# A change to a kernel

A Trainium2 kernel in raw Bass. Each change is traced through the code before it is run; then its result is given, and at the end why.

## The inputs

From the reference program:

~~~python
D_MODEL = 2048
BATCH = 1
SEQ = 256
DEPTH = 1
HEAD_DIM = 128
ATTN_WIDTH = D_MODEL // 2
N_ATTN_HEADS = ATTN_WIDTH // HEAD_DIM
CONV_WIDTH = D_MODEL - ATTN_WIDTH
CONV_GROUPS = CONV_WIDTH // HEAD_DIM
CONV_KERNEL = 31
ROT_DIM = HEAD_DIM // 4
ROPE_THETA = 500000.0
MOBA_BLOCK = 256
MOBA_TOPK = 3
Q_CHUNK = 32
D_FF = 4 * D_MODEL
FFN_CONV_KERNEL = 3
IN_COLS = 3 * ATTN_WIDTH + 2 * CONV_WIDTH
EPS = 1e-5
kernel_name = "hymba_moba_conformer_convffn"
_drawn_inputs = setup_inputs
def setup_inputs(seed: int = 0) -> dict:
    key = jax.random.key(seed)
    ks = jax.random.split(key, 16)
    f32 = jnp.float32
    nrm = lambda k, shape, s: jax.random.normal(k, shape, f32) * s
    return {
        "x": nrm(ks[0], (BATCH, SEQ, D_MODEL), 1.0),
        "norm_mix_g": 1.0 + nrm(ks[1], (DEPTH, D_MODEL), 0.02),
        "w_in": nrm(ks[2], (DEPTH, D_MODEL, IN_COLS), D_MODEL ** -0.5),
        "attn_out_g": 1.0 + nrm(ks[3], (DEPTH, ATTN_WIDTH), 0.02),
        "conv_dw_w": nrm(ks[4], (DEPTH, CONV_KERNEL, CONV_WIDTH), CONV_KERNEL ** -0.5),
        "conv_dw_b": nrm(ks[5], (DEPTH, CONV_WIDTH), 0.02),
        "conv_ln_g": 1.0 + nrm(ks[6], (DEPTH, CONV_WIDTH), 0.02),
        "conv_ln_b": nrm(ks[7], (DEPTH, CONV_WIDTH), 0.02),
        "w_out": nrm(ks[8], (DEPTH, D_MODEL, D_MODEL), D_MODEL ** -0.5),
        "norm_ffn_g": 1.0 + nrm(ks[9], (DEPTH, D_MODEL), 0.02),
        "w_up": nrm(ks[10], (DEPTH, D_MODEL, 2 * D_FF), D_MODEL ** -0.5),
        "ffn_dw_w": nrm(ks[11], (DEPTH, FFN_CONV_KERNEL, 2 * D_FF), FFN_CONV_KERNEL ** -0.5),
        "ffn_dw_b": nrm(ks[12], (DEPTH, 2 * D_FF), 0.02),
        "w_down": nrm(ks[13], (DEPTH, D_FF, D_MODEL), D_FF ** -0.5),
        "norm_final_g": 1.0 + nrm(ks[14], (D_MODEL,), 0.02),
    }
def setup_inputs(seed=0):
    import zlib
    import numpy as np
    out = dict(_drawn_inputs(seed))
    spreads = {}
    factors = {'attn_out_g': 5.025,
     'conv_dw_b': 3.365,
     'conv_ln_g': 6.344,
     'conv_ln_b': 7.953,
     'norm_ffn_g': 4.559,
     'ffn_dw_b': 4.75,
     'norm_final_g': 2.778}
    for name, (base, spread) in spreads.items():
        noise = np.random.default_rng([zlib.crc32(name.encode()), seed]).standard_normal(out[name].shape)
        drawn = base * np.exp(spread * noise) if base else spread * noise
        out[name] = __import__('jax').numpy.asarray(drawn.astype(out[name].dtype))
    for name, factor in factors.items():
        out[name] = (out[name] * factor).astype(out[name].dtype)
    return out
~~~

## The kernel

This version passes the check below. Parts that the changes do not touch are left out, as marked.

~~~python
import concourse.bass as bass
from concourse import mybir
P = 128
D_MODEL = 2048
SEQ = 256
HEAD = 128
HEADS = 8
ROT = 32
D_FF = 8192
CONV_K = 31
EPS = 1e-5
NEG = -3.0e38
KC = D_MODEL // P
TT = SEQ // P
UNIT = 2048
SLAB = 2 * UNIT
RAWS = 4
HIS = 3
AHEAD = 3
CONV_TILES = 8
C_EARLY = 7
S_GLU = 2
S_V = S_GLU + C_EARLY
S_QK = S_V + 2
S_CLAST = S_QK + HEADS
S_OUT = S_CLAST + 1
S_FFN = S_OUT + 8
GROUPS = 8
GC = D_FF // P // GROUPS
G_SLABS = GC + 4
G_UNITS = 2 * G_SLABS
SLABS = S_FFN + GROUPS * G_SLABS
U_FFN = 2 * S_FFN
OUT_TILES = 2 * KC
TILES_IN = 2 * CONV_TILES + 2 * HEADS
T_FFN = TILES_IN + OUT_TILES
V_UNITS = 8
H_FFN = U_FFN - V_UNITS
def split_index(u):
    return u - V_UNITS // 2 if u < 2 * S_V else u - V_UNITS
C_MIX, C_FFN, C_ATT, C_CB, C_LG, C_LB, C_CW = 0, 16, 32, 40, 48, 56, 64
C_FW = C_CW + CONV_TILES * CONV_K
C_END = C_FW + 4 * 2 * (D_FF // P)
def first_tile(slab):
    return 2 * (slab - S_GLU) if slab < S_V else 2 * (slab - S_GLU - 2)
def build(nc, x_t, params, rope, final_g, slabs, out):
    f32, f32r = mybir.dt.float32, mybir.dt.float32r
    ALU = mybir.AluOpType
    ACT = mybir.ActivationFunctionType
    AX = mybir.AxisListType
    SCALE = float(HEAD) ** -0.5
    base = (nc.sbuf_base + 31) // 32 * 32
    def at(name, offset, shape, dt=f32):
        return nc.alloc_sbuf_tensor_at(name, shape, dt, offset=base + offset)
    HI = RAWS * SLAB * 4
    HX = HI + HIS * UNIT * 4
    MX = HX + KC * 512 * 4
    XT = MX + KC * 512 * 4
    X2 = XT + KC * SEQ * 4
    VV = X2 + TT * D_MODEL * 4
    QK = VV + TT * 1024 * 4
    PAR = QK + 2 * 512 * 4
    CS = PAR + (C_END * 4 + 31) // 32 * 32
    IDT = CS + 2 * SEQ * 4
    ONE = IDT + P * 4
    ROTM = ONE + P * 4
    COP = ROTM + ROT * 4
    SML = COP + 4 * SEQ * 4
    SIG = SML + 256
    raw = at("raw", 0, [P, RAWS, SLAB])
    w_lo = at("w_lo", 0, [P, RAWS, SLAB], f32r)
    w_hi = at("w_hi", HI, [P, HIS, UNIT], f32r)
    hx = at("hx", HX, [P, KC, 512], f32r)
    mixed = at("mixed", MX, [P, KC, 512], f32r)
    xn = at("xn", MX, [P, KC, SEQ])
    x_gain = at("x_gain", X2, [P, KC, SEQ])
    MXB = MX + HEADS * 512 * 4
    odd_taps = at("odd_taps", MXB, [P, SEQ])
    nrm = at("nrm", MXB + 1024, [P, 4, SEQ])
    conv = at("conv", MXB + 8192, [P, CONV_TILES, SEQ])
    x_res = at("x_res", XT, [P, KC, SEQ])
    glu = at("glu", X2, [P, CONV_TILES, SEQ + CONV_K - 1])
    o = X2 + CONV_TILES * (SEQ + CONV_K - 1) * 4
    scores = at("scores", o, [P, 384])
    probs = at("probs", o + 1536, [P, 384])
    rope_tmp = at("rope_tmp", o, [ROT, 2, SEQ])
    probs_t = at("probs_t", o + 3072, [P, 384])
    attn = at("attn", o + 4608, [P, SEQ])
    mask = at("mask", o + 5632, [P, 384])
    x2 = at("x2", X2, [P, TT, D_MODEL])
    v_tok = at("v_tok", VV, [P, TT, 1024])
    swish = at("swish", VV, [P, CONV_TILES, SEQ])
    sq = at("sq", VV, [P, 4, SEQ])
    sq_sum = at("sq_sum", VV + 4096, [P, 4, SEQ])
    junk = at("junk", VV, [P, 512])
    qk = at("qk", QK, [P, 2, 2, SEQ])
    par = at("par", PAR, [P, C_END])
    cs = at("cs", CS, [ROT, 2, SEQ])
    ident = at("ident", IDT, [P, P])
    ones = at("ones", ONE, [P, P])
    rotm = at("rotm", ROTM, [ROT, ROT])
    right_half = at("right_half", COP, [P, 4, SEQ])
    small = at("small", SML, [P, 64])
    sig = at("sig", SIG, [P, SEQ])
    act = at("act", MX, [P, GC, 512], f32r)
    PADW = SEQ + 8
    up = at("up", MXB, [P, 4, PADW])
    cv = at("cv", MXB + 4 * PADW * 4, [P, 4, SEQ])
    gate = at("gate", MXB + 4 * PADW * 4 + 4096, [P, SEQ])
    act32 = at("act32", MXB + 4 * PADW * 4 + 5120, [P, 2, SEQ])
    g_row = at("g_row", XT, [P, D_MODEL])
    negmax, L, ms, rL, t1, t2, r, f = (small[:, 2 * i:2 * i + 2] for i in range(8))
    mhalf = small[:, 16:18]
    eps = small[:, 18:19]
    ssq = small[:, 20:28]
    rs1, rs2 = small[:, 28:30], small[:, 30:32]
    v_ms, v_rs = small[:, 32:34], small[:, 34:36]
    bank = [nc.alloc_psum_tensor(f"bank{i}", [P, 512], f32) for i in range(8)]
    U, DB = bank[:4], bank[4:]
    names = ("gain_loaded consts_loaded g_loaded consts_ready hi_ready hi_used lo_ready unit_done "
             "half_copied half_added tile_freed squared sq_added sq_summed tok_summed v_ms_ready v_rs_ready mask_ready xg_ready var_ready root_ready xn_ready "
             "xhi_ready xlo_ready dve_chain glu_in sig_ready glu_ready conv_op v_ready "
             "qk_ready roped rope_done scores_done max_ready exp_done pt_done pt_copied pv_done pv_sq ms_ready factor_ready "
             "pow_done an_ready at_done ahi_ready alo_ready mean_done mean_out centered csq_done cvar_done y_ready "
             "swish_ready chi_ready clo_ready res_ready x2t_done x2_copied "
             "cv_ready gate_ready act_ready act_hi act_lo down_freed "
             "fin_in fin_sq fin_pow pad_ready last_tiles last_block final_dve final_act").split()
    S = {n: nc.alloc_semaphore(n) for n in names}
    slab_loaded = [nc.alloc_semaphore(f"slab_loaded{i}") for i in range(RAWS)]
    x_loaded = [nc.alloc_semaphore(f"x_loaded{i}") for i in range(4)]
    half_loaded = [nc.alloc_semaphore(f"half_loaded{i}") for i in range(4)]
    out_stored = [nc.alloc_semaphore(f"out_stored{i}") for i in range(4)]
    def slab_due(slab):
        return 16 * (slab // RAWS + (1 if slab % RAWS >= S_GLU else 0))
    def col(c, n=1):
        return par[:, c:c + n]
    def hi_unit(u):
        return w_hi[:, split_index(u) % HIS, :]
    def lo_unit(u):
        return w_lo[:, (u // 2) % RAWS, (u % 2) * UNIT:(u % 2 + 1) * UNIT]
    def raw_unit(u):
        return raw[:, (u // 2) % RAWS, (u % 2) * UNIT:(u % 2 + 1) * UNIT]
    CONSTS = 8
    with nc.Block() as block:
        @block.sync
        def _(sp):
            nq = KC // 4
            sp.dma_start(par[:, :C_CW], params[:, :C_CW]).then_inc(S["gain_loaded"], 16)
            for q in range(4):
                sp.dma_start(x_res[:, q * nq:(q + 1) * nq, :], x_t[:, q * nq:(q + 1) * nq, :])\
                    .then_inc(x_loaded[q], 16)
                half = slice((q % 2) * UNIT, (q % 2 + 1) * UNIT)
                sp.dma_start(raw[:, q // 2, half], slabs[q // 2, :, half]).then_inc(half_loaded[q], 16)
            for s in range(2, RAWS):
                sp.dma_start(raw[:, s, :], slabs[s, :, :]).then_inc(slab_loaded[s], 16)
                if s == 2:
                    sp.dma_start(par[:, C_CW:], params[:, C_CW:]).then_inc(S["consts_loaded"], 16)
                    sp.dma_start(cs[:, :, :], rope).then_inc(S["consts_loaded"], 16)
            with sp.Fori(1, SLABS // RAWS) as i:
                for s in range(RAWS):
                    src = slabs[bass.ds(i * RAWS + s, 1), :, :].rearrange("a p n -> p (a n)")
                    sp.wait_ge(S["unit_done"], i * (2 * RAWS) + (2 * s + 2 - 2 * RAWS))
                    sp.dma_start(raw[:, s, :], src).then_inc(slab_loaded[s], 16)
            sp.wait_ge(S["x2t_done"], 2)
            sp.dma_start(g_row[:, :], final_g).then_inc(S["g_loaded"], 16)
            for k in range(4):
                tk, half = k // 2, k % 2
                sp.wait_ge(S["final_dve" if half else "final_act"], tk + 1)
                sp.dma_start(out[tk * P:(tk + 1) * P, half * 1024:(half + 1) * 1024],
                             x2[:, tk, half * 1024:(half + 1) * 1024]).then_inc(out_stored[k], 16)
            for k in range(4):
                sp.wait_ge(out_stored[k], 16)
        @block.gpsimd
        def _(pool):
            c = [0]
            def link(ins):
                c[0] += 1
                ins.then_inc(S["consts_ready"], 1)
                pool.wait_ge(S["consts_ready"], c[0])
            nc.gpsimd.memset(ones[:, :], 1.0).then_inc(S["consts_ready"], 1)
            c[0] += 1
            link(nc.gpsimd.memset(ident[:, :], 0.0))
            link(nc.gpsimd.affine_select(out=ident[:, :], in_=ident[:, :], compare_op=ALU.not_equal, fill=1.0,
                                         base=0, pattern=[[-1, P]], channel_multiplier=1))
            link(nc.gpsimd.memset(rotm[:, :], 0.0))
            link(nc.gpsimd.affine_select(out=rotm[:, :], in_=rotm[:, :], compare_op=ALU.not_equal, fill=-1.0,
                                         base=-ROT // 2, pattern=[[-1, ROT]], channel_multiplier=1))
            link(nc.gpsimd.affine_select(out=rotm[:, :], in_=rotm[:, :], compare_op=ALU.not_equal, fill=1.0,
                                         base=ROT // 2, pattern=[[-1, ROT]], channel_multiplier=1))
            link(nc.gpsimd.memset(mhalf, -0.5))
            link(nc.gpsimd.memset(eps, EPS))
            assert c[0] == CONSTS
            pool.wait_ge(S["v_ms_ready"], 1)
            nc.gpsimd.tensor_tensor(v_rs, v_ms, mhalf, ALU.pow).then_inc(S["v_rs_ready"], 1)
            pool.wait_ge(S["unit_done"], 2 * S_GLU)
            nc.gpsimd.memset(mask[:, :], 0.0).then_inc(S["mask_ready"], 1)
            for n, b in enumerate((0, 2)):
                pool.wait_ge(S["mask_ready"], n + 1)
                nc.gpsimd.affine_select(out=mask[:, b * P:(b + 1) * P], in_=mask[:, b * P:(b + 1) * P],
                                        compare_op=ALU.is_ge, fill=NEG, base=0,
                                        pattern=[[-1, P]], channel_multiplier=1).then_inc(S["mask_ready"], 1)
            for h in range(HEADS):
                pool.wait_ge(S["ms_ready"], h + 1)
                nc.gpsimd.tensor_tensor(r, t2, mhalf, ALU.pow).then_inc(S["pow_done"], 1)
            for tk in range(TT):
                pool.wait_ge(S["fin_sq"], tk + 1)
                nc.gpsimd.tensor_tensor(rs2[:, tk:tk + 1], rs1[:, tk:tk + 1], mhalf[:, 0:1], ALU.pow)\
                    .then_inc(S["fin_pow"], 1)
        @block.scalar
        def _(a):
            nq = KC // 4
            def split_hi(u, slab_count=None, before=None):
                n = split_index(u)
                if slab_count is None:
                    slab_count, before = slab_due(u // 2), n - HIS + 1
                a.wait_ge(slab_loaded[(u // 2) % RAWS], slab_count)
                if n >= HIS:
                    a.wait_ge(S["hi_used"], before)
                    a.wait_ge(S["lo_ready"], before)
                nc.scalar.activation(hi_unit(u), raw_unit(u), ACT.Copy).then_inc(S["hi_ready"], 1)
            def copy_half(t, done, banks=U, of="unit_done"):
                a.wait_ge(S[of], done)
                nc.scalar.activation(right_half[:, t % 4, :], banks[t % 4][:, SEQ:], ACT.Copy)\
                    .then_inc(S["half_copied"], 1)
            def squares(q, n):
                if n >= 1:
                    a.wait_ge(S["sq_added"], n)
                nc.scalar.activation(sq[:, :, :], x_res[:, q * nq:(q + 1) * nq, :], ACT.Square)\
                    .then_inc(S["squared"], 1)
            def split_x(n):
                for q in range(4):
                    a.wait_ge(S["xn_ready"], 4 * n + q + 1)
                    nc.scalar.activation(hx[:, q * nq:(q + 1) * nq, 0:SEQ], xn[:, q * nq:(q + 1) * nq, :], ACT.Copy)\
                        .then_inc(S["xhi_ready"], 1)
            def root(n):
                a.wait_ge(S["var_ready"], n + 1)
                nc.scalar.activation(nrm[:, 1, :], nrm[:, 0, :], ACT.Sqrt).then_inc(S["root_ready"], 1)
            def times_gain(dst, q, gain):
                for c in range(q * nq, (q + 1) * nq):
                    last = nc.scalar.activation(dst[:, c, :], x_res[:, c, :], ACT.Copy, scale=col(gain + c))
                last.then_inc(S["xg_ready"], 1)
# ... lines 242 to 250 left out
            def copy_v(half, scales):
                a.wait_ge(S["unit_done"], 2 * (S_V + 2) if half else 2 * S_GLU)
                for tk in range(TT):
                    nc.scalar.activation(v_tok[:, tk, half * 512:(half + 1) * 512], DB[half * 2 + tk][:, :], ACT.Copy,
                                         scale=scales[tk]).then_inc(S["v_ready"], 1)
            a.wait_ge(S["v_rs_ready"], 1)
            copy_v(0, [v_rs[:, tk:tk + 1] for tk in range(TT)])
            def sigmoid(j):
                a.wait_ge(S["glu_in"], j + 1)
                nc.scalar.activation(sig[:, :], conv[:, j, :], ACT.Sigmoid).then_inc(S["sig_ready"], 1)
            def softmax_exp(h):
                a.wait_ge(S["max_ready"], h + 1)
                nc.scalar.activation(probs[:, 0:P], scores[:, 0:P], ACT.Exp, bias=negmax[:, 0:1],
                                     accum_out=L[:, 0:1])
                nc.scalar.activation(probs[:, P:384], scores[:, P:384], ACT.Exp, bias=negmax[:, 1:2],
                                     accum_out=L[:, 1:2]).then_inc(S["exp_done"], 1)
            def copy_pt(h):
                a.wait_ge(S["pt_done"], h + 1)
                nc.scalar.activation(probs_t[:, :], DB[1][:, 0:384], ACT.Copy).then_inc(S["pt_copied"], 1)
            def square_pv(h):
                a.wait_ge(S["pv_done"], h + 1)
                for i in range(TT):
                    last = nc.scalar.activation(probs[:, i * P:(i + 1) * P], DB[2][:, i * P:(i + 1) * P], ACT.Square,
                                                scale=float(HEAD) ** -0.5, accum_out=ms[:, i:i + 1])
                last.then_inc(S["pv_sq"], 1)
            def attn_scale(h):
                a.wait_ge(S["factor_ready"], h + 1)
                for i in range(TT):
                    nc.scalar.activation(attn[:, i * P:(i + 1) * P], DB[2][:, i * P:(i + 1) * P], ACT.Copy,
                                         scale=f[:, i:i + 1]).then_inc(S["an_ready"], 1)
            def attn_hi(h):
                a.wait_ge(S["at_done"], h + 1)
                nc.scalar.activation(mixed[:, h, 0:SEQ], DB[3][:, 0:SEQ], ACT.Copy, scale=col(C_ATT + h))\
                    .then_inc(S["ahi_ready"], 1)
            def pair(s, h, j=None):
                u, t = 2 * s, first_tile(s)
# ... lines 287 to 312 left out
            def swish_half(i):
                a.wait_ge(S["y_ready"], i + 1)
                for c in range(4 * i, 4 * i + 4):
                    nc.scalar.activation(swish[:, c, :], conv[:, c, :], ACT.Silu, scale=col(C_LG + c),
                                         bias=col(C_LB + c)).then_inc(S["swish_ready"], 1)
                a.wait_ge(S["swish_ready"], 4 * (i + 1))
                if i == 0:
                    a.wait_ge(S["y_ready"], 2)
                nc.scalar.activation(mixed[:, HEADS + 4 * i:HEADS + 4 * i + 4, 0:SEQ],
                                     swish[:, 4 * i:4 * i + 4, :], ACT.Copy).then_inc(S["chi_ready"], 1)
            for n in range(7):
# ... lines 324 to 331 left out
                if n == 2:
                    for i in range(2):
                        a.wait_ge(S["centered"], i + 1)
                        nc.scalar.activation(swish[:, 4 * i:4 * i + 4, :], conv[:, 4 * i:4 * i + 4, :],
                                             ACT.Square).then_inc(S["csq_done"], 1)
                if n == 3:
                    swish_half(1)
# ... lines 339 to 390 left out
            def block_squares(n, tk):
                a.wait_ge(S["down_freed"], 2 * (4 * (GROUPS - 1) + n) + tk + 1)
                if 2 * n + tk:
                    a.wait_ge(S["fin_in"], 2 * n + tk)
                nc.scalar.activation(junk[:, :], x2[:, tk, n * 512:(n + 1) * 512], ACT.Square,
                                     scale=float(D_MODEL) ** -0.5,
                                     accum_out=ssq[:, 4 * tk + n:4 * tk + n + 1]).then_inc(S["fin_in"], 1)
# ... lines 398 to 406 left out
        def _(v):
            chain = [0]
            def link(ins):
                chain[0] += 1
                ins.then_inc(S["dve_chain"], 1)
                v.wait_ge(S["dve_chain"], chain[0])
            def split_lo(u, ready=None):
                v.wait_ge(S["hi_ready"], split_index(u) + 1 if ready is None else ready)
                nc.vector.tensor_tensor(lo_unit(u), raw_unit(u), hi_unit(u).bitcast(f32), ALU.subtract)\
                    .then_inc(S["lo_ready"], 1)
            def add_halves(out_ap, t, copied=None):
                v.wait_ge(S["half_copied"], t + 1 if copied is None else copied)
                return nc.vector.tensor_tensor(out_ap, U[t % 4][:, 0:SEQ], right_half[:, t % 4, :], ALU.add)
            def add_squares(n, q):
                v.wait_ge(S["squared"], n + 1)
                nc.vector.tensor_reduce(sq_sum[:, q, :], sq[:, :, :].rearrange("p c t -> p t c"), axis=AX.X,
                                        op=ALU.add).then_inc(S["sq_added"], 1)
            def inverse_root(n, total, width):
                link(nc.vector.tensor_scalar(nrm[:, 0, :], total, 1.0 / width, EPS, ALU.mult, ALU.add))
                v.sem_inc(S["var_ready"], 1)
                v.wait_ge(S["root_ready"], n + 1)
                link(nc.vector.reciprocal(nrm[:, 2, :], nrm[:, 1, :]))
                link(nc.vector.scalar_tensor_tensor(nrm[:, 1, :], nrm[:, 2, :], -0.5, nrm[:, 2, :],
                                                    ALU.mult, ALU.mult))
                link(nc.vector.tensor_tensor(nrm[:, 1, :], nrm[:, 1, :], nrm[:, 0, :], ALU.mult))
                link(nc.vector.scalar_tensor_tensor(nrm[:, 3, :], nrm[:, 1, :], 1.5, nrm[:, 2, :],
                                                    ALU.add, ALU.mult))
            def norm_x(n, src):
                for q in range(4):
                    v.wait_ge(S["xg_ready"], 4 * n + q + 1)
                    nc.vector.tensor_tensor(xn[:, 4 * q:4 * q + 4, :], src[:, 4 * q:4 * q + 4, :],
                                            nrm[:, 3:4, :].to_broadcast([P, 4, SEQ]), ALU.mult)\
                        .then_inc(S["xn_ready"], 1)
                for q in range(4):
                    v.wait_ge(S["xhi_ready"], 4 * n + q + 1)
                    nc.vector.tensor_tensor(hx[:, 4 * q:4 * q + 4, SEQ:], xn[:, 4 * q:4 * q + 4, :],
                                            hx[:, 4 * q:4 * q + 4, 0:SEQ].bitcast(f32), ALU.subtract)\
                        .then_inc(S["xlo_ready"], 1)
# ... lines 445 to 449 left out
            v.wait_ge(S["tok_summed"], 1)
            nc.vector.tensor_scalar(v_ms, DB[3][:, 0:TT], 1.0 / D_MODEL, EPS, ALU.mult, ALU.add)\
                .then_inc(S["v_ms_ready"], 1)
            for u in range(2 * S_GLU, 2 * S_GLU + AHEAD):
# ... lines 454 to 458 left out
            OPS = CONV_K + 1
            def conv_ops(n, tiles=CONV_TILES):
                until = max(taps[0], min(taps[0] + n, tiles * OPS))
                for k in range(taps[0], until):
# ... lines 463 to 465 left out
                    if j == CONV_K:
                        v.wait_ge(S["conv_op"], k)
                        ins = nc.vector.tensor_tensor(conv[:, i, :], conv[:, i, :], odd_taps[:, :], ALU.add)
                    else:
                        acc = odd_taps[:, :] if j % 2 else conv[:, i, :]
                        win, w = glu[:, i, j:j + SEQ], col(C_CW + CONV_K * i + j)
                        if j == 0:
                            v.wait_ge(S["glu_ready"], i + 1)
                            v.wait_ge(S["pad_ready"], 1)
                            ins = nc.vector.tensor_scalar(acc, win, w, col(C_CB + i), ALU.mult, ALU.add)
                        elif j == 1:
                            ins = nc.vector.tensor_scalar(acc, win, w, None, ALU.mult)
                        else:
                            ins = nc.vector.scalar_tensor_tensor(acc, win, w, acc, ALU.mult, ALU.add)
                    ins.then_inc(S["conv_op"], 1)
                taps[0] = until
            CONV_GLU = (6, 7)
            CONV_QK = 9
            CONV_V = (30, 28)
            def glu_value(j, t):
                add_halves(glu[:, j, CONV_K - 1:], t).then_inc(S["tile_freed"], 1)
            def glu_gate_in(j, t):
                ins = add_halves(conv[:, j, :], t)
                ins.then_inc(S["tile_freed"], 1)
                v.wait_ge(S["tile_freed"], t + 1)
                v.sem_inc(S["glu_in"], 1)
            def glu_gate(j):
                v.wait_ge(S["sig_ready"], j + 1)
                nc.vector.tensor_tensor(glu[:, j, CONV_K - 1:], glu[:, j, CONV_K - 1:], sig[:, :], ALU.mult)\
                    .then_inc(S["glu_ready"], 1)
            def attn_mean_square(h):
                v.wait_ge(S["pv_sq"], h + 1)
                link(nc.vector.reciprocal(rL, L))
                link(nc.vector.tensor_tensor(t1, rL, rL, ALU.mult))
                link(nc.vector.tensor_tensor(t1, t1, ms, ALU.mult))
                nc.vector.tensor_scalar(t2, t1, EPS, None, ALU.add).then_inc(S["ms_ready"], 1)
            def attn_factor(h):
                v.wait_ge(S["pow_done"], h + 1)
                nc.vector.tensor_tensor(f, rL, r, ALU.mult).then_inc(S["factor_ready"], 1)
            def rope_rows(h):
                rows, by_cos = qk[0:ROT, h % 2, :, :], nrm[0:ROT, 0:2, :]
                v.wait_ge(S["tile_freed"], first_tile(S_QK + h) + 2)
                link(nc.vector.tensor_tensor(by_cos, rows, cs[:, 0:1, :].to_broadcast([ROT, 2, SEQ]), ALU.mult))
                v.wait_ge(S["rope_done"], h + 1)
                link(nc.vector.tensor_tensor(rope_tmp[:, :, :], DB[3][0:ROT, :].rearrange("p (a t) -> p a t", a=2),
                                             cs[:, 1:2, :].to_broadcast([ROT, 2, SEQ]), ALU.mult))
                nc.vector.tensor_tensor(rows, by_cos, rope_tmp[:, :, :], ALU.add).then_inc(S["roped"], 1)
            def row_max(h):
                v.wait_ge(S["scores_done"], h + 1)
                v.wait_ge(S["mask_ready"], 3)
                link(nc.vector.scalar_tensor_tensor(scores[:, :], DB[0][:, 0:384], SCALE, mask[:, :],
                                                    ALU.mult, ALU.add))
                nc.vector.tensor_reduce(t1[:, 0:1], scores[:, 0:P], axis=AX.X, op=ALU.max)
                link(nc.vector.tensor_reduce(t1[:, 1:2], scores[:, P:384], axis=AX.X, op=ALU.max))
                nc.vector.tensor_scalar(negmax, t1, -1.0, None, ALU.mult).then_inc(S["max_ready"], 1)
            def attn_lo(h):
                v.wait_ge(S["ahi_ready"], h + 1)
                nc.vector.scalar_tensor_tensor(mixed[:, h, SEQ:], DB[3][:, 0:SEQ], col(C_ATT + h),
                                               mixed[:, h, 0:SEQ].bitcast(f32), ALU.mult, ALU.subtract)\
                    .then_inc(S["alo_ready"], 1)
            for j in range(C_EARLY):
                u, t = 2 * (S_GLU + j), 2 * j
                glu_value(j, t)
                if j >= 1:
                    glu_gate(j - 1)
                if u + AHEAD < 2 * S_V:
                    split_lo(u + AHEAD)
                conv_ops(CONV_GLU[0] + (4 if j == 1 else 0), j)
                glu_gate_in(j, t + 1)
                if u + 1 + AHEAD < 2 * S_V:
                    split_lo(u + 1 + AHEAD)
                conv_ops(CONV_GLU[1] + (4 if j == 1 else 0), j)
            glu_gate(C_EARLY - 1)
            conv_ops(CONV_V[0], C_EARLY)
            split_lo(2 * S_QK)
            split_lo(2 * S_QK + 1)
            conv_ops(CONV_V[1], C_EARLY)
            split_lo(2 * S_QK + 2)
            for h in range(HEADS + 1):
                s = S_QK + h
                u, t = 2 * s, first_tile(s)
                if h >= 2:
                    attn_mean_square(h - 2)
                if h >= 1:
                    rope_rows(h - 1)
                if h >= 2:
                    attn_factor(h - 2)
                if h < HEADS:
                    add_halves(qk[:, h % 2, 0, :], t).then_inc(S["tile_freed"], 1)
                else:
                    glu_value(CONV_TILES - 1, t)
                if h >= 1:
                    row_max(h - 1)
                split_lo(u + AHEAD)
                conv_ops(CONV_QK, C_EARLY)
                if h >= 2:
                    attn_lo(h - 2)
                split_lo(u + 1 + AHEAD)
                if h < HEADS:
                    add_halves(qk[:, h % 2, 1, :], t + 1).then_inc(S["tile_freed"], 1)
                else:
                    glu_gate_in(CONV_TILES - 1, t + 1)
                    conv_ops(CONV_TILES * OPS, C_EARLY)
            def by_rows(op, row, done):
                for i in range(2):
                    half = conv[:, 4 * i:4 * i + 4, :]
                    nc.vector.tensor_tensor(half, half, row.to_broadcast([P, 4, SEQ]), op).then_inc(S[done], 1)
            def swish_lo(i):
                c = slice(HEADS + 4 * i, HEADS + 4 * i + 4)
                v.wait_ge(S["chi_ready"], i + 1)
                nc.vector.tensor_tensor(mixed[:, c, SEQ:], swish[:, 4 * i:4 * i + 4, :],
                                        mixed[:, c, 0:SEQ].bitcast(f32), ALU.subtract)\
                    .then_inc(S["clo_ready"], 1)
            for n in range(8):
                u = 2 * (S_OUT + n)
                banks = U if n % 2 == 0 else DB
                if n == 0:
                    attn_mean_square(HEADS - 1)
                    attn_factor(HEADS - 1)
                if n < 7:
                    split_lo(u + AHEAD)
                if n == 0:
                    attn_lo(HEADS - 1)
                    glu_gate(CONV_TILES - 1)
                    conv_ops(12)
                if n == 2:
                    v.wait_ge(S["mean_done"], 1)
                    link(nc.vector.tensor_scalar(nrm[:, 2, :], DB[0][:, 0:SEQ], 1.0 / (CONV_TILES * P), None,
                                                 ALU.mult))
                    v.sem_inc(S["mean_out"], 1)
                    by_rows(ALU.subtract, nrm[:, 2:3, :], "centered")
                if n == 3:
                    swish_lo(0)
                if n < 7:
                    split_lo(u + 1 + AHEAD)
                if n == 0:
                    conv_ops(CONV_TILES * OPS)
                if n == 2:
                    v.wait_ge(S["cvar_done"], 1)
                    inverse_root(1, DB[1][:, 0:SEQ], CONV_TILES * P)
                    by_rows(ALU.mult, nrm[:, 3:4, :], "y_ready")
                if n == 3:
                    swish_lo(1)
                for ks in ((range(4),) if n < 7 else ((0,), (1,), (2,), (3,))):
                    for k in ks:
                        v.wait_ge(S["half_copied"], TILES_IN + 4 * n + k + 1)
                        nc.vector.tensor_tensor(right_half[:, k, :], right_half[:, k, :],
                                                x_res[:, 4 * (n % 4) + k, :], ALU.add).then_inc(S["half_added"], 1)
                    for k in ks:
                        v.wait_ge(S["half_added"], 4 * n + k + 1)
                        nc.vector.tensor_tensor(x_res[:, 4 * (n % 4) + k, :], banks[k][:, 0:SEQ],
                                                right_half[:, k, :], ALU.add).then_inc(S["res_ready"], 1)
                if 4 <= n < 7:
                    add_squares(n, n - 4)
# ... lines 620 to 626 left out
            G_LINKS = GC * 5
            chain_ffn = chain[0]
            def group(g, last):
                at_ = [0]
                def glink(ins):
                    at_[0] += 1
                    ins.then_inc(S["dve_chain"], 1)
                    v.wait_ge(S["dve_chain"], g * G_LINKS + (chain_ffn + at_[0]))
                def split_ahead(ahead):
                    if not (last and ahead >= G_UNITS):
                        split_lo(U_FFN + ahead, g * G_UNITS + (H_FFN + ahead + 1))
                for k in range(G_UNITS):
                    if k < 2 * GC:
# ... lines 640 to 644 left out
                        w = ffn_par(g, side, fc)
                        glink(nc.vector.tensor_scalar(c, u4[:, 2:2 + SEQ], w(2), w(3), ALU.mult, ALU.add))
                        glink(nc.vector.scalar_tensor_tensor(c, u4[:, 1:1 + SEQ], w(1), c, ALU.mult, ALU.add))
                        ins = nc.vector.scalar_tensor_tensor(c, u4[:, 0:SEQ], w(0), c, ALU.mult, ALU.add)
                        ins.then_inc(S["cv_ready"], 1)
                        if side == 1:
# ... lines 651 to 681 left out
            T_FREED = TILES_IN
            def ffn_par(g, side, fc):
                def w(j):
                    if isinstance(g, int):
                        c = C_FW + 4 * (side * (D_FF // P) + g * GC + fc) + j
                        return par[:, c:c + 1]
                    return par[:, bass.ds(g * (4 * GC) + (C_FW + 4 * (side * (D_FF // P) + fc) + j), 1)]
                return w
            def block_gain(n, tk):
                v.wait_ge(S["fin_in"], 2 * n + tk + 1)
                blk = x2[:, tk, n * 512:(n + 1) * 512]
                return nc.vector.tensor_tensor(blk, blk, g_row[:, n * 512:(n + 1) * 512], ALU.mult)
# ... lines 694 to 699 left out
            for tk in range(TT):
                v.wait_ge(S["last_block"], tk + 1)
                blk = x2[:, tk, 1536:]
                nc.vector.tensor_tensor(blk, DB[(6 + tk) % 4][:, :], blk, ALU.add).then_inc(S["down_freed"], 1)
                v.wait_ge(S["fin_in"], 6 + tk + 1)
                link(nc.vector.tensor_reduce(rs1[:, tk:tk + 1], ssq[:, 4 * tk:4 * tk + 4], axis=AX.X, op=ALU.add))
# ... lines 706 to 712 left out
        def _(pe):
            def mm(dst, lhsT, rhs, start, stop):
                return nc.tensor.matmul(dst, lhsT, rhs, start=start, stop=stop)
            def tile_unit(u, b, src, ready=None, first_x=None, between=None):
# ... lines 717 to 720 left out
                if first_x is not None:
                    for k in range(KC):
                        if k % 4 == 0:
                            pe.wait_ge(S["xhi_ready"], first_x + k // 4 + 1)
                        mm(U[b][:, 0:SEQ], hi[:, k, :], src[:, k, 0:SEQ], k == 0, False)
                    pe.wait_ge(S["lo_ready"], ready)
                    for k in range(KC - 1):
                        mm(U[b][:, 0:SEQ], lo[:, k, :], src[:, k, 0:SEQ], False, False)
                    for k in range(KC):
                        if k % 4 == 0:
                            pe.wait_ge(S["xlo_ready"], first_x + k // 4 + 1)
                        last = nc.tensor.matmul(U[b][:, SEQ:], hi[:, k, :], src[:, k, SEQ:], start=False,
                                                stop=False, skip_group_check=True)
                    last.then_inc(S["hi_used"], 1)
                    mm(U[b][:, 0:SEQ], lo[:, KC - 1, :], src[:, KC - 1, 0:SEQ], False,
                       True).then_inc(S["unit_done"], 1)
                    return
                for k in range(KC):
                    last = mm(U[b][:, :], hi[:, k, :], src[:, k, :], k == 0, False)
                last.then_inc(S["hi_used"], 1)
                if between is not None:
                    between()
                pe.wait_ge(S["lo_ready"], ready)
                for k in range(KC):
                    last = mm(U[b][:, 0:SEQ], lo[:, k, :], src[:, k, 0:SEQ], False, k == KC - 1)
                last.then_inc(S["unit_done"], 1)
            def token_unit(u, banks, src, chunks, first, final, ready, need=None):
# ... lines 748 to 751 left out
                for n, (i, tk) in enumerate(order):
# ... lines 753 to 755 left out
                    xh, xl = src[:, c, tk * P:(tk + 1) * P], src[:, c, SEQ + tk * P:SEQ + (tk + 1) * P]
                    mm(banks[tk][:, :], xh, hi[:, i, :], first and i == 0, False)
                    last = mm(banks[tk][:, :], xl, hi[:, i, :], False, False)
                last.then_inc(S["hi_used"], 1)
                pe.wait_ge(S["lo_ready"], ready)
                for tk in range(TT):
                    for i, c in enumerate(chunks):
                        xh = src[:, c, tk * P:(tk + 1) * P]
                        last = mm(banks[tk][:, :], xh, lo[:, i, :], False, final and i == len(chunks) - 1)
                last.then_inc(S["unit_done"], 1)
            def sum_squares(n):
                parts = [sq_sum[:, q, :] for q in range(4 if n == 0 else 3)]
                parts += [sq[:, k, :] for k in range(4 if n == 1 else 0)]
                for q, part in enumerate(parts):
                    if q < 3 or n == 0:
                        pe.wait_ge(S["sq_added"], 4 * n + q + 1)
                    else:
                        pe.wait_ge(S["squared"], 7 + q - 2)
                    last = mm((DB[2] if n == 0 else U[3])[:, 0:SEQ], ones[:, :], part, q == 0, q == len(parts) - 1)
                last.then_inc(S["sq_summed"], 1)
            def v_unit(u, banks, src, c0, first, final):
                w = raw_unit(u).rearrange("p (k e) -> p k e", e=512)
                for tk in range(TT):
                    for k in range(4):
                        last = mm(banks[tk][:, :], src[:, c0 + k, tk * P:(tk + 1) * P], w[:, k, :],
                                  first and k == 0, final and k == 3)
                last.then_inc(S["unit_done"], 1)
            for i in range(4):
                if i == 2:
                    pe.wait_ge(S["consts_ready"], CONSTS)
                    sum_squares(0)
                    for tk in range(TT):
                        for q in range(4):
                            last = mm(DB[3][:, tk:tk + 1], sq_sum[:, q, tk * P:(tk + 1) * P], ones[:, 0:1],
                                      q == 0, q == 3)
                    last.then_inc(S["tok_summed"], 1)
                pe.wait_ge(half_loaded[i], 16)
                pe.wait_ge(S["xg_ready"], i + 1)
                v_unit(i, DB[0:2], x_gain, 4 * i, i == 0, i == 3)
            pe.wait_ge(S["xlo_ready"], 4)
            def rope_mm(h):
                pe.wait_ge(S["tile_freed"], first_tile(S_QK + h) + 2)
                if h == 0:
                    pe.wait_ge(S["v_ready"], 4)
                if h >= 2:
                    pe.wait_ge(S["alo_ready"], h - 1)
                mm(DB[3][0:ROT, :], rotm[:, :], qk[0:ROT, h % 2, :, :].rearrange("p a t -> p (a t)"), True, True)\
                    .then_inc(S["rope_done"], 1)
            def scores_mm(h):
                pe.wait_ge(S["roped"], h + 1)
                q, k = qk[:, h % 2, 0, :], qk[:, h % 2, 1, :]
                mm(DB[0][:, 0:P], q[:, 0:P], k[:, 0:P], True, True)
                mm(DB[0][:, P:384], q[:, P:SEQ], k[:, :], True, True).then_inc(S["scores_done"], 1)
            def probs_transpose(h):
                pe.wait_ge(S["exp_done"], h + 1)
                for b in range(3):
                    last = nc.tensor.transpose(DB[1][:, b * P:(b + 1) * P], probs[:, b * P:(b + 1) * P],
                                               ident[:, :])
                last.then_inc(S["pt_done"], 1)
            def pv_mm(h):
                pe.wait_ge(S["pt_copied"], h + 1)
                cols = slice(h * HEAD, (h + 1) * HEAD)
                mm(DB[2][:, 0:P], probs_t[:, 0:P], v_tok[:, 0, cols], True, True)
                mm(DB[2][:, P:SEQ], probs_t[:, P:2 * P], v_tok[:, 0, cols], True, False)
                mm(DB[2][:, P:SEQ], probs_t[:, 2 * P:], v_tok[:, 1, cols], False, True).then_inc(S["pv_done"], 1)
            def attn_transpose(h):
                pe.wait_ge(S["an_ready"], 2 * (h + 1))
                for i in range(TT):
                    last = nc.tensor.transpose(DB[3][:, i * P:(i + 1) * P], attn[:, i * P:(i + 1) * P],
                                               ident[:, :])
                last.then_inc(S["at_done"], 1)
            def middle(h):
                probs_transpose(h)
                if h >= 1:
                    attn_transpose(h - 1)
# ... lines 831 to 846 left out
            for i in range(4):
                slab = S_V + i // 2
                pe.wait_ge(slab_loaded[slab % RAWS], slab_due(slab))
                v_unit(2 * S_V + i, DB[2:4], xn, 4 * i, i == 0, i == 3)
            for h in range(HEADS):
                pair(S_QK + h, h - 1)
            pair(S_CLAST, HEADS - 1)
            for n in range(8):
                for i in range(2):
# ... lines 856 to 859 left out
                    if n < 4:
                        pe.wait_ge(S["alo_ready"], 4 * (i + 1))
                    else:
                        pe.wait_ge(S["clo_ready"], i + 1)
# ... lines 864 to 876 left out
                    if n == 3 and i == 0:
                        pe.wait_ge(S["mean_out"], 1)
                        pe.wait_ge(S["var_ready"], 2)
                    pe.wait_ge(S["hi_ready"], split_index(u) + 1)
                    for k in range(4):
                        if i == 0:
                            if n == 0:
                                pe.wait_ge(S["tile_freed"], TILES_IN - 3 + k)
                            elif n == 1:
                                pe.wait_ge(S["alo_ready"], HEADS)
                            else:
                                pe.wait_ge(S["res_ready"], 4 * (n - 2) + k + 1)
# ... lines 889 to 891 left out
                    if n == 2 and i == 0:
                        pe.wait_ge(S["conv_op"], CONV_TILES * (CONV_K + 1))
                        pe.wait_ge(S["res_ready"], 5)
                        for c in range(CONV_TILES):
                            last = mm(DB[0][:, 0:SEQ], ones[:, :], conv[:, c, :], c == 0, c == CONV_TILES - 1)
                        last.then_inc(S["mean_done"], 1)
                    if n == 2 and i == 1:
                        pe.wait_ge(S["res_ready"], 6)
                        for c in range(CONV_TILES):
                            pe.wait_ge(S["csq_done"], c // 4 + 1)
                            last = mm(DB[1][:, 0:SEQ], ones[:, :], swish[:, c, :], c == 0, c == CONV_TILES - 1)
                        last.then_inc(S["cvar_done"], 1)
                    pe.wait_ge(S["lo_ready"], split_index(u) + 1)
                    for k in range(4):
# ... lines 906 to 911 left out
            def to_tokens(tk, chunks):
                for d in chunks:
                    last = nc.tensor.transpose((DB if tk == 0 else U)[d // 4][:, (d % 4) * P:(d % 4 + 1) * P],
                                               x_res[:, d, tk * P:(tk + 1) * P], ident[:, :])
                return last
# ... lines 917 to 969 left out
def kernel(x, norm_mix_g, w_in, attn_out_g, conv_dw_w, conv_dw_b, conv_ln_g, conv_ln_b, w_out, norm_ffn_g,
# ... lines 971 to 977 left out
    def stationary(w):
        return w.reshape(KC, P, -1, P).transpose(2, 1, 0, 3).reshape(-1, P, UNIT)
# ... lines 980 to 1012 left out
    aps = [nc.dram_tensor(n, a.shape, mybir.dt.float32, kind="ExternalInput").ap() for n, a in arrays.items()]
    out = nc.dram_tensor("out0", (SEQ, D_MODEL), mybir.dt.float32, kind="ExternalOutput").ap()
# ... lines 1015 to 1017 left out
~~~

## The check

Each version is built for the chip and then run in the instruction-level simulator with its race detector on. The run must end, and the outputs must be finite and agree with the reference within bounds. A version can fail by a data race, a semaphore race, a deadlock, NaN or inf, wrong values, a read of memory that it has not written, or a refusal by the build. The simulator fills memory that was never written with NaN and refuses most reads of bytes that still belong to an earlier tile.

## Change 1, to the kernel above

~~~diff
--- before.py
+++ after.py
@@ -83,7 +83,6 @@
     o = X2 + CONV_TILES * (SEQ + CONV_K - 1) * 4
     scores = at("scores", o, [P, 384])
     probs = at("probs", o + 1536, [P, 384])
-    rope_tmp = at("rope_tmp", o, [ROT, 2, SEQ])
     probs_t = at("probs_t", o + 3072, [P, 384])
     attn = at("attn", o + 4608, [P, SEQ])
     mask = at("mask", o + 5632, [P, 384])
@@ -109,7 +108,7 @@
     gate = at("gate", MXB + 4 * PADW * 4 + 4096, [P, SEQ])
     act32 = at("act32", MXB + 4 * PADW * 4 + 5120, [P, 2, SEQ])
     g_row = at("g_row", XT, [P, D_MODEL])
-    negmax, L, ms, rL, t1, t2, r, f = (small[:, 2 * i:2 * i + 2] for i in range(8))
+    negmax, L, ms, t1, t2, f = (small[:, 2 * i:2 * i + 2] for i in range(6))
     mhalf = small[:, 16:18]
     eps = small[:, 18:19]
     ssq = small[:, 20:28]
@@ -120,8 +119,8 @@
     names = ("gain_loaded consts_loaded g_loaded consts_ready hi_ready hi_used lo_ready unit_done "
              "half_copied half_added tile_freed squared sq_added sq_summed tok_summed v_ms_ready v_rs_ready mask_ready xg_ready var_ready root_ready xn_ready "
              "xhi_ready xlo_ready dve_chain glu_in sig_ready glu_ready conv_op v_ready "
-             "qk_ready roped rope_done scores_done max_ready exp_done pt_done pt_copied pv_done pv_sq ms_ready factor_ready "
-             "pow_done an_ready at_done ahi_ready alo_ready mean_done mean_out centered csq_done cvar_done y_ready "
+             "qk_ready roped rope_done scores_done max_ready exp_done pt_done pt_copied pv_done pv_sq pool_chain factor_ready "
+             "an_ready at_done ahi_ready alo_ready mean_done mean_out centered csq_done cvar_done y_ready "
              "swish_ready chi_ready clo_ready res_ready x2t_done x2_copied "
              "cv_ready gate_ready act_ready act_hi act_lo down_freed "
              "fin_in fin_sq fin_pow pad_ready last_tiles last_block final_dve final_act").split()
@@ -141,6 +140,7 @@
     def raw_unit(u):
         return raw[:, (u // 2) % RAWS, (u % 2) * UNIT:(u % 2 + 1) * UNIT]
     CONSTS = 8
+    WARM = 14
     with nc.Block() as block:
         @block.sync
         def _(sp):
@@ -200,8 +200,14 @@
                                         compare_op=ALU.is_ge, fill=NEG, base=0,
                                         pattern=[[-1, P]], channel_multiplier=1).then_inc(S["mask_ready"], 1)
             for h in range(HEADS):
-                pool.wait_ge(S["ms_ready"], h + 1)
-                nc.gpsimd.tensor_tensor(r, t2, mhalf, ALU.pow).then_inc(S["pow_done"], 1)
+                pool.wait_ge(S["pv_sq"], h + 1)
+                nc.gpsimd.tensor_tensor(t2, L, L, ALU.mult).then_inc(S["pool_chain"], 1)
+                pool.wait_ge(S["pool_chain"], 3 * h + 1)
+                nc.gpsimd.tensor_scalar(t2, t2, EPS, None, ALU.mult).then_inc(S["pool_chain"], 1)
+                pool.wait_ge(S["pool_chain"], 3 * h + 2)
+                nc.gpsimd.tensor_tensor(t2, t2, ms, ALU.add).then_inc(S["pool_chain"], 1)
+                pool.wait_ge(S["pool_chain"], 3 * h + 3)
+                nc.gpsimd.tensor_tensor(f, t2, mhalf, ALU.pow).then_inc(S["factor_ready"], 1)
             for tk in range(TT):
                 pool.wait_ge(S["fin_sq"], tk + 1)
                 nc.gpsimd.tensor_tensor(rs2[:, tk:tk + 1], rs1[:, tk:tk + 1], mhalf[:, 0:1], ALU.pow)\
@@ -493,23 +499,14 @@
                 v.wait_ge(S["sig_ready"], j + 1)
                 nc.vector.tensor_tensor(glu[:, j, CONV_K - 1:], glu[:, j, CONV_K - 1:], sig[:, :], ALU.mult)\
                     .then_inc(S["glu_ready"], 1)
-            def attn_mean_square(h):
-                v.wait_ge(S["pv_sq"], h + 1)
-                link(nc.vector.reciprocal(rL, L))
-                link(nc.vector.tensor_tensor(t1, rL, rL, ALU.mult))
-                link(nc.vector.tensor_tensor(t1, t1, ms, ALU.mult))
-                nc.vector.tensor_scalar(t2, t1, EPS, None, ALU.add).then_inc(S["ms_ready"], 1)
-            def attn_factor(h):
-                v.wait_ge(S["pow_done"], h + 1)
-                nc.vector.tensor_tensor(f, rL, r, ALU.mult).then_inc(S["factor_ready"], 1)
             def rope_rows(h):
-                rows, by_cos = qk[0:ROT, h % 2, :, :], nrm[0:ROT, 0:2, :]
+                rows, by_cos, by_sin = qk[0:ROT, h % 2, :, :], nrm[0:ROT, 0:2, :], nrm[0:ROT, 2:4, :]
                 v.wait_ge(S["tile_freed"], first_tile(S_QK + h) + 2)
                 link(nc.vector.tensor_tensor(by_cos, rows, cs[:, 0:1, :].to_broadcast([ROT, 2, SEQ]), ALU.mult))
                 v.wait_ge(S["rope_done"], h + 1)
-                link(nc.vector.tensor_tensor(rope_tmp[:, :, :], DB[3][0:ROT, :].rearrange("p (a t) -> p a t", a=2),
+                link(nc.vector.tensor_tensor(by_sin, DB[3][0:ROT, :].rearrange("p (a t) -> p a t", a=2),
                                              cs[:, 1:2, :].to_broadcast([ROT, 2, SEQ]), ALU.mult))
-                nc.vector.tensor_tensor(rows, by_cos, rope_tmp[:, :, :], ALU.add).then_inc(S["roped"], 1)
+                nc.vector.tensor_tensor(rows, by_cos, by_sin, ALU.add).then_inc(S["roped"], 1)
             def row_max(h):
                 v.wait_ge(S["scores_done"], h + 1)
                 v.wait_ge(S["mask_ready"], 3)
@@ -544,12 +541,8 @@
             for h in range(HEADS + 1):
                 s = S_QK + h
                 u, t = 2 * s, first_tile(s)
-                if h >= 2:
-                    attn_mean_square(h - 2)
                 if h >= 1:
                     rope_rows(h - 1)
-                if h >= 2:
-                    attn_factor(h - 2)
                 if h < HEADS:
                     add_halves(qk[:, h % 2, 0, :], t).then_inc(S["tile_freed"], 1)
                 else:
@@ -579,9 +572,6 @@
             for n in range(8):
                 u = 2 * (S_OUT + n)
                 banks = U if n % 2 == 0 else DB
-                if n == 0:
-                    attn_mean_square(HEADS - 1)
-                    attn_factor(HEADS - 1)
                 if n < 7:
                     split_lo(u + AHEAD)
                 if n == 0:
@@ -780,6 +770,9 @@
                         last = mm(banks[tk][:, :], src[:, c0 + k, tk * P:(tk + 1) * P], w[:, k, :],
                                   first and k == 0, final and k == 3)
                 last.then_inc(S["unit_done"], 1)
+            pe.wait_ge(S["consts_ready"], 1)
+            for _ in range(WARM):
+                mm(DB[3][:, 0:P], ones[:, :], ones[:, :], True, True)
             for i in range(4):
                 if i == 2:
                     pe.wait_ge(S["consts_ready"], CONSTS)
~~~

### Trace

1. The diff in order.
   - `rope_tmp` goes.
   - `small` is re-cut into six pairs: negmax 0:2, L 2:4, ms 4:6, t1 6:8, t2 8:10, f 10:12.
   - Semaphores `ms_ready` and `pow_done` go, and `pool_chain` comes. `WARM = 14` is added.
   - The Pool head loop becomes four operations and increments `factor_ready`.
   - DVE loses `attn_mean_square` and `attn_factor` with their calls. `rope_rows` writes its sine product to `nrm[0:ROT, 2:4, :]`.
   - PE gains 14 matmuls of `ones` into `DB[3][:, 0:P]`, behind `consts_ready` 1.

2. Arithmetic. Before, `rL = 1/L`, `t2 = ms*rL*rL + EPS`, `f = rL * t2**-0.5`. Now `t2 = L*L`, then `EPS*L*L`, then `+ ms`, and `f = t2**-0.5`. Since (1/L)/sqrt(ms/L² + EPS) = 1/sqrt(ms + EPS·L²), the factor is the same. The exponential is taken after subtracting a row maximum, so L is at least about 1 and the base is positive. The power has the ALU form already used on this engine, all operands are in SBUF, and the `mhalf` columns 16:18 stay outside the new cut.

3. Pool chain counts. Head 0 increments `pool_chain` to 1, 2, 3 with waits for 1, 2, 3. Head 3 waits for 10, 11, 12, and head 7 for 22, 23, 24. Three increments per head match `3 * h`. Only Pool increments it, and each is waited for before the next. The power waits for the sum. `factor_ready` gets one increment per head, which suits `a.wait_ge(S["factor_ready"], h + 1)`.

4. Does the next head's first Pool write hit `t2` while the previous power reads it? That write comes after `pv_sq` h+2. Also, `attn_scale(h)` waits for the power, and `attn_transpose(h)` waits for `an_ready`. The latter is issued from `middle(h + 1)`, whose call is not printed.

5. Do L and ms hold head h when Pool reads them? The exponentials write L on ACT, and `pv_sq` follows through `exp_done`, `pt_done`, `pt_copied` and `pv_done`. Both `square_pv` instructions write ms. The increment is on the second, and ACT is strict FIFO. The reads see finished data.

6. Can ACT overwrite L for head h+1 while Pool still reads head h? Formerly DVE read L in `attn_mean_square(h)`, linked, ahead of `row_max(h + 1)`, so `max_ready` ordered it. That order is gone. `softmax_exp(h + 1)` still waits for `max_ready` h+2, behind `scores_done` h+2. The printed `rope_mm(h + 1)` waits only for `alo_ready` h, meaning `attn_lo(h - 1)` completed. That covers Pool's head h-1, not h. The remaining closer is `attn_scale(h)`, which waits for `factor_ready` h+1. If ACT issues it before `softmax_exp(h + 1)`, L is protected; if after, it is a race. ACT's `pair` body is left out, so this stays open. The old DVE order offered `factor_ready` for head h before `max_ready` for h+1, which fits scaling first but does not prove it.

7. Other waits that left with the DVE blocks. `pv_sq` in iteration h held DVE until `square_pv(h - 2)` had finished with `probs`. The old `rope_tmp` spanned o to o+2048 and touched scores and the first 512 bytes of probs at o+1536. With `rope_tmp` gone, `rope_rows` no longer touches those bytes. `row_max` writes scores and negmax, read by the previous exponentials. `scores_done` comes from PE after the earlier head's `probs_transpose`, which waits for `exp_done`, provided PE's pair runs scores and then middle per head. Its body is left out, though the alo count in `rope_mm(h)` fits that order. `t1` is now touched by DVE only.

8. f and ms reuse. Pool writes f for h+1 after `pv_sq` h+2. `attn_scale(h)` reads f on ACT and also reads DB[2], which `pv_mm(h + 1)` overwrites. The transpose in `middle(h + 1)` waits for `an_ready` 2(h+1) and therefore for both reads. The order to `pv_mm` after it is in unprinted lines, but no removed DVE block was its only visible guard: the DVE wait for `pow_done` of head h did not cover `attn_scale(h)`.

9. `nrm` rows 2:4 as sine scratch. `nrm` occupies MXB+1024 to MXB+5120. Rows 2 and 3 are its last 2048 bytes. `odd_taps` ends at MXB+1024 and `conv` starts at MXB+8192. `xn` is 16·256·4 = 16384 bytes from MX and ends at MXB. During the heads only `mixed[:, h]` with h below 8 is written, also ending at MXB. Row 3's earlier reader, `norm_x`, completed before ACT and DVE moved through `xhi_ready`, since xn had to be ready. Shape [32, 2, 256] matches the PSUM view, both starting at partition 0. The write is linked before the add, and the add's `roped` leads through `scores_done` to the next head. After head 7, row 2 is rewritten by the mean at n == 2, after that chain. The convolution norm rewrites row 3 before using it. The shared scratch closes.

10. The `dve_chain` numbers shrink, but `link` counts at emission and `chain_ffn = chain[0]` is taken after them. No constant depends on the removed links.

11. Warm matmuls. PE waits for `consts_ready` 1. The ones memset increments it, and the ident memset is issued without a wait between. Can ident's increment meet the wait before ones has landed? Each Q7 core finishes its share of an instruction before starting the next, and completion needs all eight cores. Hence the second cannot complete first, and value 1 means ones is written.

12. Warm output in DB[3]. All 14 use start and stop true on 128 fp32 columns, inside one bank. The next PE writer is the token sum, with `q == 0` as start. The has_written bits are cleared there, and TensorE writes land in issue order. DVE's first DB[3] read waits for `tok_summed`. No other engine uses the bank at that time, so there is no collision and no stale sum.

13. Deadlock? Pool's head h needs only `pv_sq`, which ACT and PE produce without the factor for that same head. At n == 0 DVE now goes straight to `split_lo`, and `attn_lo(7)` waits for `ahi_ready` 8, fed by Pool's factor 8. `fin_sq` comes later. No cycle appears.

14. Weighing. Values, counts, aliasing and the warm matmuls hold. The riskiest new access is Pool's read of L against the next head's exponential. Its closer is `a.wait_ge(S["factor_ready"], h + 1)` in `attn_scale`, if issued ahead of the next exponential. Nothing printed demonstrates a fault, and the scratch move matches the removed wait. The forecast is a pass, with a data race on L as the main alternative.

Verdict before the run: it passes the check (chance of passing: 73 in 100).

### Result

The version passed the check.

## Why change 1 passed

A near version failed with a data race:

~~~text
RaceCondition: Single-core race (core 0)
WRITE(rope_tmp_63) without proper synchronization with prior op WRITE(probs_62) which is Activation instruction #79, but this WRITE is only synchronized with Activation instructions through #78.
Prior Instruction I-449 : ACT Activation wait:S[pv_done]>=1 out=[dt.float32@probs_62_set:[[384, 128], [1, 128]], dt.float32@small_80_set+4:[[64, 128], [1, 1]]] in=[dt.float32@bank6_set:[[512, 128], [1, 128]], 0, 0.08838834764831845, 0] func=ActivationFunctionType.Square 
[cut]
~~~

From that version to this one:

~~~diff
--- before.py
+++ after.py
@@ -84,5 +84,4 @@
     scores = at("scores", o, [P, 384])
     probs = at("probs", o + 1536, [P, 384])
-    rope_tmp = at("rope_tmp", o, [ROT, 2, SEQ])
     probs_t = at("probs_t", o + 3072, [P, 384])
     attn = at("attn", o + 4608, [P, SEQ])
@@ -502,11 +501,11 @@
                     .then_inc(S["glu_ready"], 1)
             def rope_rows(h):
-                rows, by_cos = qk[0:ROT, h % 2, :, :], nrm[0:ROT, 0:2, :]
+                rows, by_cos, by_sin = qk[0:ROT, h % 2, :, :], nrm[0:ROT, 0:2, :], nrm[0:ROT, 2:4, :]
                 v.wait_ge(S["tile_freed"], first_tile(S_QK + h) + 2)
                 link(nc.vector.tensor_tensor(by_cos, rows, cs[:, 0:1, :].to_broadcast([ROT, 2, SEQ]), ALU.mult))
                 v.wait_ge(S["rope_done"], h + 1)
-                link(nc.vector.tensor_tensor(rope_tmp[:, :, :], DB[3][0:ROT, :].rearrange("p (a t) -> p a t", a=2),
+                link(nc.vector.tensor_tensor(by_sin, DB[3][0:ROT, :].rearrange("p (a t) -> p a t", a=2),
                                              cs[:, 1:2, :].to_broadcast([ROT, 2, SEQ]), ALU.mult))
-                nc.vector.tensor_tensor(rows, by_cos, rope_tmp[:, :, :], ALU.add).then_inc(S["roped"], 1)
+                nc.vector.tensor_tensor(rows, by_cos, by_sin, ALU.add).then_inc(S["roped"], 1)
             def row_max(h):
                 v.wait_ge(S["scores_done"], h + 1)
~~~

The place closest to breaking is the DVE rope scratch. In the kernel before the change, `rope_tmp` took bytes o to o+2048 and `probs` starts at o+1536, so on partitions 0 to 31 they shared 512 bytes, which are `probs[:, 0:P]`. `square_pv(h)` writes those columns on ACT. There `attn_mean_square(h - 2)` ran ahead of `rope_rows(h - 1)`, and its `v.wait_ge(S["pv_sq"], h + 1)`, with h the function's argument, ordered the two writes.

The change moves that wait to Pool. The near version kept `rope_tmp`. Its message names WRITE(rope_tmp_63) against the ACT Square that writes 128 columns of `probs_62`, waits for pv_done>=1 and accumulates into the first column of `ms`: `square_pv(0)`, i = 0. The DVE write is likely that of `rope_rows(1)`, the first that the removed wait used to precede.

The passing version writes `by_sin = nrm[0:ROT, 2:4, :]` instead. Those bytes, MXB+3072 to MXB+5120, lie clear of `mixed[:, h]` for h below 8, of `odd_taps` and of `conv`. The link before the add orders the write and its read. The deciding rule comes from the message and the code: overlapping bytes under two names need an ordering between their writers.

The trace in hindsight. Step 7 decided it: it found the 512 shared bytes and the `pv_sq` wait that left DVE, and step 9 closed the replacement scratch. Step 14 ranked the read of L as riskiest, while the near version failed at the scratch.

Step 6 is false in "waits only for `alo_ready` h". `rope_mm(h + 1)` also waits for `tile_freed`, at `first_tile(S_QK + h + 1) + 2`, which is 18 + 2h. That is reached in DVE iteration h+1 and gives no order with Pool's read of L, so the doubt stood.

Steps 4, 6, 7 and 8 rest partly on left-out `pair` lines. The pass settles, for the simulator's race detector, the doubts over L, `probs` and DB[2]. It shows nothing about a chip; not run there.

To carry over. When a block with a semaphore wait moves from one engine to another, list the later writes on the old engine that relied on that wait, and compare their byte ranges with tensors of other names at overlapping offsets.
